# A change to a kernel

A Trainium2 kernel in raw Bass. Each change is traced through the code before it is run; then its result is given, and at the end why.

## The inputs

From the reference program:

~~~python
D_MODEL = 2048
BATCH = 1
SEQ = 256
DEPTH = 2
DEC_BATCH = 1
DEC_SEQ = 32
PAST_LEN = 128
CHUNK = 64
SUB = 16
N_MIXERS = 2
N_HG_LAYERS = (DEPTH + 1) // 2
N_MLA_LAYERS = DEPTH // 2
HG_EXPAND = 128
HG_HEADS = D_MODEL // HG_EXPAND
HG_DK = HG_EXPAND
HG_DV = D_MODEL // HG_HEADS
HG_DIM = HG_HEADS * HG_DK
MLA_HEADS = 16
Q_LORA = 512
KV_LORA = 512
NOPE_DIM = 128
ROPE_DIM = 64
V_DIM = 128
ROPE_BASE = 10000.0
Q_BLOCK = 128
D_FF = 5632
CONV_K = 3
EPS = 1e-6
kernel_name = 'hybrid_hgrn2_mla_convffn_stream_step'
F32 = jnp.float32
_drawn_inputs = setup_inputs
def setup_inputs(seed: int = 0) -> dict:
    key = jax.random.key(seed)
    ks = jax.random.split(key, 24)
    nrm = lambda k, shape, scale: jax.random.normal(k, shape, F32) * scale
    gain = lambda k, shape: 1.0 + 0.05 * jax.random.normal(k, shape, F32)
    return {
        'x_prompt': nrm(ks[0], (BATCH, SEQ, D_MODEL), 1.0),
        'x_sample': nrm(ks[1], (DEC_BATCH, DEC_SEQ, D_MODEL), 1.0),
        'state_hgrn': nrm(ks[2], (N_HG_LAYERS, DEC_BATCH, HG_HEADS, HG_DK, HG_DV), 0.5),
        'cache_ckv': nrm(ks[3], (N_MLA_LAYERS, DEC_BATCH, PAST_LEN, KV_LORA), 1.0),
        'cache_kpe': nrm(ks[4], (N_MLA_LAYERS, DEC_BATCH, PAST_LEN, ROPE_DIM), 1.0),
        'state_conv': nrm(ks[5], (DEPTH, DEC_BATCH, CONV_K - 1, 2 * D_FF), 1.0),
        'norm_w': gain(ks[6], (DEPTH, 4, D_MODEL)),
        'lb_logits': nrm(ks[7], (DEPTH + 1, HG_DIM), 0.1),
        'hgrn_w_in': nrm(ks[8], (N_HG_LAYERS, D_MODEL, 4 * HG_DIM), D_MODEL ** -0.5),
        'hgrn_gnorm_w': gain(ks[9], (N_HG_LAYERS, HG_DV)),
        'hgrn_w_out': nrm(ks[10], (N_HG_LAYERS, HG_HEADS * HG_DV, D_MODEL), (HG_HEADS * HG_DV) ** -0.5),
        'mla_w_down': nrm(ks[11], (N_MLA_LAYERS, D_MODEL, Q_LORA + KV_LORA + ROPE_DIM), D_MODEL ** -0.5),
        'mla_q_norm_w': gain(ks[12], (N_MLA_LAYERS, Q_LORA)),
        'mla_kv_norm_w': gain(ks[13], (N_MLA_LAYERS, KV_LORA)),
        'mla_w_uq': nrm(ks[14], (N_MLA_LAYERS, Q_LORA, MLA_HEADS * (NOPE_DIM + ROPE_DIM)), Q_LORA ** -0.5),
        'mla_w_ukv': nrm(ks[15], (N_MLA_LAYERS, KV_LORA, MLA_HEADS * (NOPE_DIM + V_DIM)), KV_LORA ** -0.5),
        'mla_w_out': nrm(ks[16], (N_MLA_LAYERS, MLA_HEADS * V_DIM, D_MODEL), (MLA_HEADS * V_DIM) ** -0.5),
        'ffn_w_in': nrm(ks[17], (DEPTH, D_MODEL, 2 * D_FF), D_MODEL ** -0.5),
        'ffn_conv_w': nrm(ks[18], (DEPTH, CONV_K, 2 * D_FF), CONV_K ** -0.5),
        'ffn_conv_b': nrm(ks[19], (DEPTH, 2 * D_FF), 0.02),
        'ffn_w_out': nrm(ks[20], (DEPTH, D_FF, D_MODEL), D_FF ** -0.5),
    }
def setup_inputs(seed=0):
    import zlib
    import numpy as np
    out = dict(_drawn_inputs(seed))
    spreads = {}
    factors = {}
    for name, (base, spread) in spreads.items():
        noise = np.random.default_rng([zlib.crc32(name.encode()), seed]).standard_normal(out[name].shape)
        drawn = base * np.exp(spread * noise) if base else spread * noise
        out[name] = __import__('jax').numpy.asarray(drawn.astype(out[name].dtype))
    for name, factor in factors.items():
        out[name] = (out[name] * factor).astype(out[name].dtype)
    return out
~~~

## The kernel

This version passes the check below. Parts that the changes do not touch are left out, as marked.

~~~python
import math
from contextlib import ExitStack
import concourse.bass as bass
from concourse import mybir
F32 = mybir.dt.float32
F32R = mybir.dt.float32r
U32 = mybir.dt.uint32
ALU = mybir.AluOpType
ACT = mybir.ActivationFunctionType
AX_X = mybir.AxisListType.X
P = 128
TP = 256
TS = 32
T = TP + TS
PAST = 128
TK = TP + PAST + TS
# ... lines 17 to 20 left out
LATENT = 4
# ... lines 22 to 27 left out
def trunk_program(nc, a):
# ... lines 29 to 34 left out
    SCALE = float(P + 64) ** -0.5
# ... lines 36 to 59 left out
    TILES = {name: tiles for name, _, _, tiles in order}
    def chunks_of(phase, i):
        return FIRST[phase] if phase in FIRST and isinstance(i, int) and i == 0 else CHUNKS[phase]
    class Chunk:
        def __init__(self, phase, i, k):
            n = len(CHUNKS[phase])
            at = chunk0[phase] + k
            self.first = isinstance(i, int) and at + i * n < RING
            self.slot = (at + (i * n if isinstance(i, int) else 0)) % RING
            assert isinstance(i, int) or n % RING == 0
            self.number = i * n + at
            if isinstance(i, int):
                self.load = (at + i * n) // RING
            else:
                self.load = i * (n // RING) + at // RING
# ... lines 75 to 77 left out
    with ExitStack() as ctx:
        def sb(name, shape, dt=F32):
            return ctx.enter_context(nc.sbuf_tensor(name, shape, dt))
        def sem(name):
            return ctx.enter_context(nc.semaphore(name))
        psum = [ctx.enter_context(nc.psum_tensor(f"bank{n}", [P, 512], F32)) for n in range(5)]
        scores3 = ctx.enter_context(nc.psum_tensor("bank5", [P, 3, 512], F32))
        psum += [scores3[:, n, :] for n in range(3)]
# ... lines 86 to 88 left out
        X = sb("X", [P, KT, T])
        h_hi = sb("h_hi", [P, max(KT * T, LATENT * (T + TK))], F32R)
        h_lo = sb("h_lo", [P, max(KT * T, LATENT * (T + TK))], F32R)
        taken = {"mixer": 0, "ffn": 0}
        with ExitStack() as mixer:
            def sbm(name, shape, dt=F32):
                taken["mixer"] += 4 * math.prod(shape[1:])
                return mixer.enter_context(nc.sbuf_tensor(name, shape, dt))
# ... lines 97 to 105 left out
        with ExitStack() as ffn:
            def sbf(name, shape, dt=F32):
                taken["ffn"] += 4 * math.prod(shape[1:])
                return ffn.enter_context(nc.sbuf_tensor(name, shape, dt))
# ... lines 110 to 115 left out
        Y = sb("Y", [P, max(KT, 16), T])
# ... lines 117 to 120 left out
        ident = sb("ident", [P, P])
# ... lines 122 to 130 left out
        lat_w = sb("lat_w", [P, 2, LATENT])
# ... lines 132 to 162 left out
        def split_hi(act, phase, i, k):
# ... lines 164 to 168 left out
            act.activation(w_hi[:, ch.slot, 0:n], raw[:, ch.slot, 0:n], ACT.Copy).then_inc(hi_done, 1)
# ... lines 170 to 175 left out
        def product(pe, out, ch, unit, rhs_hi, rhs_lo, start, stop):
            w = slice(unit * P, (unit + 1) * P)
# ... lines 178 to 180 left out
        def tile_chunks(phase, i, t):
            return [k for k, (tt, _, _) in enumerate(chunks_of(phase, i)) if tt == t]
# ... lines 183 to 188 left out
        def split_next(eng, split, phase, ks):
            if phase in NEXT:
                for k in ks:
                    split(eng, NEXT[phase], 0, k)
        def gemm_chunk(pe, phase, i, k, hi, lo, kt, ready=None):
# ... lines 194 to 197 left out
            bank = psum[(ch.tile + (i * TILES[phase] if isinstance(i, int) else 0)) % 4]
            for u in range(ch.units):
# ... lines 200 to 202 left out
                mm = product(pe, bank[:, 0:T], ch, u, hi[:, kk, :], lo[:, kk, :], kk == 0, kk == kt - 1)
# ... lines 204 to 206 left out
        def gemm_first(pe, phase, s):
# ... lines 208 to 212 left out
            for kk in range(a0.units):
                pe.wait_ge(h_ready, KT * s + kk + 1)
                for ch in (a0, a1):
                    mm = product(pe, psum[ch.tile][:, 0:T], ch, kk, H_HI[:, kk, :], H_LO[:, kk, :], kk == 0, False)
                    if kk == a0.units - 1:
                        mm.then_inc(chunk_done, 1)
            for k in range(2, 8):
                gemm_chunk(pe, phase, 0, k, H_HI, H_LO, KT, (h_ready, KT * s) if k == 4 else None)
                if k == 5:
                    pe.wait_ge(x_added, KT * (s + 1))
                    pe.matmul(psum[STAT][:, 0:T], ones[:], ssx[:], start=True, stop=True).then_inc(n_sum, 1)
        def gemm_late(pe, phase, part, hi, lo, done, counts):
            if part == 0:
                pe.wait_ge(evacuated, tile_number(phase, 0, 0))
            if part < 4:
                gemm_chunk(pe, phase, 0, part, hi, lo, KT)
            elif part < 8:
                ch = Chunk(phase, 0, part)
                pe.wait_ge(lo_done, ch.number + 1)
                if part == 4:
                    pe.wait_ge(done, counts[0])
                for kk in range(ch.start, KT - 2):
                    product(pe, psum[ch.tile][:, 0:T], ch, kk - ch.start, hi[:, kk, :], lo[:, kk, :], False, False)
            else:
                kk = KT - 2 + (part - 8)
                pe.wait_ge(done, counts[part - 7])
                for k in range(4, 8):
                    ch = Chunk(phase, 0, k)
                    mm = product(pe, psum[ch.tile][:, 0:T], ch, kk - ch.start, hi[:, kk, :], lo[:, kk, :], False, kk == KT - 1)
# ... lines 242 to 244 left out
        BL = 96
# ... lines 246 to 248 left out
        assert NB * BL == T and TP % BL == 64 and TS == 32
        class HG:
# ... lines 251 to 260 left out
            B = base[:, o + 6 * T:o + 7 * T]
# ... lines 262 to 270 left out
        names = ["scaled", "exps", "clamped", "logs", "sigmoids", "fgates", "keys", "gates", "logf", "decays", "ends_exp", "diffs",
                 "diffs_exp", "ke_ready", "pairs_ready", "v_turned", "v_tok", "k_turned", "k_tok", "levels_done",
                 "att_ready", "updates", "first_state", "second_state", "states", "zeroed", "o_raw", "o_squared", "o_summed", "o_logs", "o_rstd", "o_scaled",
                 "o_ready", "o_hi", "o_done", "s_loaded", "s_stored", "lb_ready"]
        S = {n: sem("h_" + n) for n in names}
        TR, SU, GS, OV = psum[4], psum[5], psum[6], psum[7]
        ENDS = [(0, BL), (BL, BL), (2 * BL, TP - 2 * BL), (TP, TS)]
# ... lines 278 to 301 left out
        def hgrn_act(act, j, gemm, main, tail):
# ... lines 303 to 305 left out
            if main:
# ... lines 307 to 309 left out
                act.activation(vfm[:], psum[2][:, 0:T], ACT.Copy).then_inc(evacuated, 1)
            hi(2); hi(3)
            if main:
                act.wait_ge(chunk_done, last_chunk(IN, r, 3))
                act.activation(graw[:], psum[3][:, 0:T], ACT.Copy).then_inc(evacuated, 1)
            if tail:
                act.wait_ge(S["k_turned"], t + 1)
                act.activation(ktok[0:BL, 0:2, :], TR[0:BL, 0:2 * P], ACT.Copy)
                act.activation(ktok[0:64, 2, :], TR[0:64, 2 * P:3 * P], ACT.Copy)
                act.activation(ktok[64:BL, 3, :], TR[64:BL, 2 * P:3 * P], ACT.Copy).then_inc(S["k_tok"], 1)
            hi(4)
            if main:
                act.wait_ge(S["scaled"], 4 * r + 4)
                act.activation(HG.EX[:, 0:T], HG.EX[:, 0:T], ACT.Exp, scale=-1.0)
                act.activation(HG.EX[:, T:2 * T], qraw[:], ACT.Exp, scale=-1.0)
                act.activation(HG.EX[:, 2 * T:3 * T], graw[:], ACT.Exp, scale=-1.0).then_inc(S["exps"], 1)
                act.wait_ge(S["clamped"], r + 1)
                act.activation(HG.SG, HG.EX, ACT.Ln, bias=1.0).then_inc(S["logs"], 1)
                act.wait_ge(S["logs"], r + 1)
                act.activation(HG.SG, HG.SG, ACT.Exp, scale=-1.0).then_inc(S["sigmoids"], 1)
# ... lines 330 to 334 left out
            if tail:
                act.wait_ge(S["o_raw"], t + 1)
                act.activation(o_sq, OV[:, 0:T], ACT.Square).then_inc(S["o_squared"], 1)
                act.wait_ge(S["states"], t + 1)
                for n, out in enumerate((a["o_hp"], a["o_hs"])):
# ... lines 340 to 343 left out
            if main:
                act.wait_ge(S["v_turned"], r + 1)
                act.activation(vtok[0:BL, :, :], TR[0:BL, 0:3 * P], ACT.Copy).then_inc(S["v_tok"], 1)
# ... lines 347 to 349 left out
                act.activation(HG.EB, HG.B, ACT.Exp)
                for n, (b0, bn) in enumerate(ENDS):
                    e = act.activation(HG.EE[:, b0:b0 + bn], HG.B[:, b0:b0 + bn], ACT.Exp, scale=-1.0,
                                       bias=HG.B[:, b0 + bn - 1:b0 + bn])
                e.then_inc(S["ends_exp"], 1)
            hi(7)
            if main:
                act.wait_ge(S["diffs"], r + 1)
                act.activation(HG.Z[:, 0:HG.ZN], HG.Z[:, 0:HG.ZN], ACT.Exp).then_inc(S["diffs_exp"], 1)
            if tail:
                act.wait_ge(S["o_summed"], t + 1)
                act.activation(LR, GS[:, 0:T], ACT.Ln, scale=1.0 / P, bias=eps[:, 0:1]).then_inc(S["o_logs"], 1)
                act.wait_ge(S["o_logs"], t + 1)
                act.activation(RSA, LR, ACT.Exp, scale=-0.5).then_inc(S["o_rstd"], 1)
            if gemm:
# ... lines 365 to 367 left out
                act.activation(HG.EX[:, 0:T], psum[0][:, 0:T], ACT.Copy).then_inc(evacuated, 1)
                act.wait_ge(chunk_done, last_chunk(IN, j, 1))
                act.activation(qraw[:], psum[1][:, 0:T], ACT.Copy).then_inc(evacuated, 1)
            if tail:
                act.wait_ge(S["o_ready"], t + 1)
                act.activation(o_hi[:, bass.ds(t, 1), :], on.unsqueeze(1), ACT.Copy).then_inc(S["o_hi"], 1)
        def hgrn_dve(dve, j, gemm, main, tail):
# ... lines 375 to 377 left out
            if tail:
# ... lines 379 to 382 left out
                dve.copy_predicated(att, ident[0:BL, 0:BL].bitcast(U32).unsqueeze(1).to_broadcast([BL, NB, BL]),
# ... lines 384 to 405 left out
            if tail:
                dve.wait_ge(S["updates"], t + 1)
                if not isinstance(t, int) or t > 0:
                    dve.wait_ge(S["s_stored"], 32 * t)
                    dve.wait_ge(S["o_raw"], t)
# ... lines 411 to 418 left out
                dve.scalar_tensor_tensor(out=s_new[:, 0, :], in0=s_mid[:, 1, :], scalar=HG.EB[:, TP - 1:TP],
# ... lines 420 to 473 left out
            if tail:
                dve.wait_ge(S["o_hi"], t + 1)
                dve.tensor_tensor(o_lo[:, bass.ds(t, 1), :], on.unsqueeze(1), o_hi[:, bass.ds(t, 1), :].bitcast(F32),
                                  ALU.subtract).then_inc(S["o_done"], 1)
        def hgrn_pe(pe, j, gemm, main, tail):
# ... lines 479 to 484 left out
            def late(k):
                gemm_late(pe, "hgrn_out", k, o_hi, o_lo, S["o_done"], (HEADS - 2, HEADS - 1, HEADS))
            mm(0); mm(1)
            if main:
# ... lines 489 to 491 left out
                for n in range(NB):
                    tr = pe.transpose(TR[0:BL, n * P:(n + 1) * P], vfm[:, n * BL:(n + 1) * BL], ident[:])
                tr.then_inc(S["v_turned"], 1)
# ... lines 495 to 505 left out
            if tail:
                pe.wait_ge(S["states"], t + 1)
                for n in range(NB):
                    c = n * BL
                    pe.matmul(OV[:, c:c + BL], vtok[0:BL, n, :], att[:, n, :], start=True, stop=(n == 0), skip_group_check=True)
                    if n == 1:
                        pe.matmul(OV[:, c:c + BL], s_mid[:, 0, :], qb[:, c:c + BL], start=False, stop=True, skip_group_check=True)
                    if n == 2:
                        pe.matmul(OV[:, c:TP], s_mid[:, 1, :], qb[:, c:TP], start=False, stop=False, skip_group_check=True)
                        ov = pe.matmul(OV[:, TP:T], s_old[:], qb[:, TP:T], start=False, stop=True, skip_group_check=True)
                ov.then_inc(S["o_raw"], 1)
# ... lines 517 to 522 left out
            if main:
                pe.wait_ge(S["ke_ready"], r + 1)
                pe.wait_ge(S["v_tok"], r + 1)
                for n in range(NB):
                    tr = pe.transpose(TR[0:BL, n * P:(n + 1) * P], ke[:, n * BL:(n + 1) * BL], ident[:])
                tr.then_inc(S["k_turned"], 1)
            mm(7)
            if main:
# ... lines 531 to 533 left out
                for n in range(NB):
                    out, c = scores3[0:BL, n, :], n * BL
                    pe.matmul(out[:, 0:BL + BL // 2], key[:, c:c + BL], qz[:, n, :], start=True, stop=True)
                    for l in range(1, NEAR):
                        z = z_level(l)[:, c:c + BL]
                        at = BL + l * (BL // 2)
                        pe.matmul(out[:, at:at + BL // 2], z, halves(z, 2 ** l)[1], start=True, stop=True)
# ... lines 541 to 548 left out
        def hgrn_pool(pool, j):
            for t, x in enumerate((HG.EX[:, 0:T], qraw, vfm, graw)):
# ... lines 551 to 578 left out
        def out_act(act, phase, i, t):
# ... lines 580 to 584 left out
            act.activation(yt[:, t % 4, :], psum[t % 4][:, 0:T], ACT.Copy).then_inc(evacuated, 1)
# ... lines 586 to 647 left out
        for s, (post, pre) in enumerate(stages):
# ... lines 649 to 653 left out
        def rstd(act, n, bank, out, width):
            act.wait_ge(n_sum, n + 1)
            act.activation(out, bank[:, 0:T], ACT.Ln, scale=1.0 / width, bias=eps[:, 0:1]).then_inc(n_log, 1)
            act.wait_ge(n_log, n + 1)
            act.activation(out, out, ACT.Exp, scale=-0.5).then_inc(n_rstd, 1)
# ... lines 659 to 661 left out
        def pre_stat_act(act, s):
            rstd(act, stat[s, "pre"], psum[STAT], RSB, D)
        def norm_act(act, s):
            post, pre = stages[s]
            load_set(act, EXP_LN_SET)
            if post:
                rstd(act, stat[s, "post"], psum[4], RSA, D)
            if pre:
                lb_, wb = pre
                for k in range(KT):
# ... lines 672 to 676 left out
                    act.activation(H_HI[:, k, :], X[:, k, :], ACT.Copy, scale=norm_w[:, lb_, wb, k:k + 1]).then_inc(n_hi, 1)
# ... lines 678 to 689 left out
        def norm_pe(pe, s):
# ... lines 691 to 693 left out
            pe.matmul(psum[4][:, 0:T], ones[:], ssq[:], start=True, stop=True).then_inc(n_sum, 1)
# ... lines 695 to 726 left out
        def ffn_act(act, layer, half, i, gemm, prev):
# ... lines 728 to 737 left out
            def evac(i, t):
# ... lines 739 to 743 left out
                act.activation(yt[:, t, :], psum[t][:, 0:T], ACT.Copy).then_inc(evacuated, 1)
# ... lines 745 to 747 left out
            def g_top(i, jj):
                act.wait_ge(prod_done, f_hid(layer, half, i, jj) + 1)
                act.activation(g_hi[:, bass.ds(i * 2 + jj, 1), :], prod[:, jj:jj + 1, :], ACT.Copy).then_inc(g_hi_done, 1)
# ... lines 751 to 769 left out
        def ffn_dve(dve, layer, half, i, gemm, prev):
# ... lines 771 to 792 left out
            def gated(i, jj):
                dve.wait_ge(silu_done, f_hid(layer, half, i, jj) + 1)
                dve.wait_ge(conv_done, f_tile(layer, half, i, 2 * jj + 1) + 5)
                dve.tensor_tensor(prod[:, jj, 0:TP], cv[:, 2 * jj, 0:TP], cv[:, 2 * jj + 1, 0:TP], ALU.mult)
                dve.tensor_tensor(prod[:, jj, TP:T], cv[:, 2 * jj, TP + 2:T + 2], cv[:, 2 * jj + 1, TP + 2:T + 2],
                                  ALU.mult).then_inc(prod_done, 1)
            def g_rest(i, jj):
                dve.wait_ge(g_hi_done, f_hid(layer, half, i, jj) + 1)
                at = bass.ds(i * 2 + jj, 1)
                dve.tensor_tensor(g_lo[:, at, :], prod[:, jj:jj + 1, :], g_hi[:, at, :].bitcast(F32),
# ... lines 803 to 820 left out
        def ffn_pool(pool, layer, half, i):
            phase = f"ffn_in{layer}{half}"
            for t in range(4):
                pool.wait_ge(evacuated, tile_number(phase, i, t) + 1)
                pool.wait_ge(conv_done, f_tile(layer, half, i, t) + 1)
                pool.tensor_tensor(ext[:, t, 2:2 + TP], yt[:, t, 0:TP], RSB[:, 0:TP], ALU.mult)
                pool.tensor_tensor(ext[:, t, 4 + TP:EXT], yt[:, t, TP:T], RSB[:, TP:T], ALU.mult).then_inc(f_scaled, 1)
                at = bass.ds(f_col(half, i, t), 1)
                pool.tensor_copy(ext[:, t:t + 1, 2 + TP:4 + TP], conv_old[:, layer, at, :])
                pool.wait_ge(f_scaled, f_tile(layer, half, i, t) + 5)
                new = ext[:, t, EXT - 2 * (TS + 2):EXT].rearrange("p (s c) -> p s c", c=TS + 2)[:, :, TS:TS + 2]
                pool.tensor_copy(conv_new[:, at, :].rearrange("p a (s c) -> p (a s) c", c=2), new).then_inc(rows_done, 1)
# ... lines 833 to 839 left out
        CK_HI = h_hi[:, 0:LATENT * TK].rearrange("p (k t) -> p k t", t=TK)
        CK_LO = h_lo[:, 0:LATENT * TK].rearrange("p (k t) -> p k t", t=TK)
        CQ_HI = h_hi[:, LATENT * TK:LATENT * (T + TK)].rearrange("p (k t) -> p k t", t=T)
        CQ_LO = h_lo[:, LATENT * TK:LATENT * (T + TK)].rearrange("p (k t) -> p k t", t=T)
        assert LATENT * TK <= UNITS * T
        cache = Y[:, 9:12, :].rearrange("p k t -> p (k t)")[:, 0:LATENT * PAST].rearrange("p (k t) -> p k t", t=PAST)
        kpe = Y[:, 12:14, :].rearrange("p k t -> p (k t)")[:, 0:TK]
        m = {n: sem("m_" + n) for n in [
            "cache_in", "squared", "summed", "lat_stat", "lat_log", "lat_rstd", "kv_scaled", "q_scaled", "kv_hi", "q_hi",
            "kv_ready", "cq_ready", "swapped_k", "kpe_parts", "kpe_ready", "out_dma",
            "swapped", "rope_parts", "q_ready", "scores", "masked", "maxes", "bounds", "probs", "recips", "normed",
            "v_turned", "v_tok", "p_turned", "p_tok", "o_raw", "o_hi", "o_done"]}
        qn = [qraw[:], graw[:]]
        qp = vfm[:]
        kn = [lev[:, n, 0:TK] for n in range(2)]
        values = row_tiles[:, 7:10, :].rearrange("p k t -> p (k t)")
        vf = [values[:, n * TK:(n + 1) * TK] for n in range(2)]
        qr = [key[:], row4]
        r1, r2 = row5, gate[:]
        vt = [g_f32 for g_f32 in (Y[:, 0:2, :].rearrange("p k t -> p (k t)")[:, 0:4 * P],
                                  Y[:, 2:4, :].rearrange("p k t -> p (k t)")[:, 0:4 * P])]
        PR = TP + P + PAST + TS
        pr = [Y[:, 4:6, :].rearrange("p k t -> p (k t)")[:, 0:PR], Y[:, 6:8, :].rearrange("p k t -> p (k t)")[:, 0:PR]]
        pt = [ktok[:, 0:3, :].rearrange("p a b -> p (a b)"), vtok[:].rearrange("p a b -> p (a b)")]
        pt_s = [s_new[:, 0, 0:2 * TS], s_new[:, 1, 0:2 * TS]]
        mx = sb("mx", [P, 2, 3])
        nb = sb("nb", [P, 2, 3])
# ... lines 867 to 873 stand in the diff
        def latent_rstd(act, n, bank, out):
            act.wait_ge(m["lat_stat"], n + 1)
            act.activation(out, bank[:, 0:T], ACT.Ln, scale=1.0 / (LATENT * P), bias=eps[:, 0:1]).then_inc(m["lat_log"], 1)
            act.wait_ge(m["lat_log"], n + 1)
            act.activation(out, out, ACT.Exp, scale=-0.5).then_inc(m["lat_rstd"], 1)
        def down_splits(eng, split, ks):
            for k in ks:
                split(eng, "down", 0, k)
        def down_act(act):
            down_splits(act, split_hi, to_split("down", 0, 0))
            pre_stat_act(act, 2)
            for t in range(4):
                split_hi(act, "down", 0, 8 + t)
                out_act(act, "down", 0, t)
            down_splits(act, split_hi, (12, 13))
            out_act(act, "down", 0, 4)
            down_splits(act, split_hi, (14, 15))
            latent_rstd(act, 0, psum[STAT], RSA)
            down_splits(act, split_hi, (16, 17))
            act.wait_ge(chunk_done, Chunk("down", 0, 13).number + 1)
            act.wait_ge(m["cache_in"], 16 * (LATENT + 2))
            act.activation(CK_HI[:, :, TP:TP + PAST], cache, ACT.Copy)
            act.wait_ge(m["kv_scaled"], LATENT)
            act.activation(CK_HI[:, :, 0:TP], Y[:, KV, 0:TP], ACT.Copy)
            act.activation(CK_HI[:, :, TP + PAST:TK], Y[:, KV, TP:T], ACT.Copy).then_inc(m["kv_hi"], 1)
            for t in range(5, 9):
                split_next(act, split_hi, "down", (t - 5,))
                out_act(act, "down", 0, t)
            latent_rstd(act, 1, psum[7], RSB)
            for k in range(LATENT):
                act.wait_ge(m["q_scaled"], k + 1)
                act.activation(CQ_HI[:, k, :], Y[:, k, :], ACT.Copy).then_inc(m["q_hi"], 1)
        def latent_scale(dve, n, ks, scaled):
            dve.wait_ge(m["lat_rstd"], n + 1)
            for k in ks:
                dve.scalar_tensor_tensor(out=Y[:, k, :], in0=Y[:, k, :], scalar=lat_w[:, k // LATENT, k % LATENT:k % LATENT + 1],
                                         in1=(RSB, RSA)[k // LATENT], op0=ALU.mult, op1=ALU.mult).then_inc(scaled, 1)
        def down_out_dve(dve, t):
            done = y_count["down"][0] + t
            y = Y[:, DOWN[t], :]
            dve.wait_ge(evacuated, tile_number("down", 0, t) + 1)
            dve.tensor_tensor(y, yt[:, t % 4, :], RSB, ALU.mult).then_inc(y_done, 1)
            if t == 0:
                return
            dve.wait_ge(y_done, done + 1)
            if t == 1 + LATENT:
                dve.wait_ge(m["lat_stat"], 1)
            if (t - 1) % LATENT == 0:
                dve.tensor_tensor(ssq[:], y, y, ALU.mult).then_inc(m["summed"], 1)
                return
            dve.tensor_tensor(sq[:], y, y, ALU.mult).then_inc(m["squared"], 1)
            dve.wait_ge(m["squared"], t - 1 - (t - 1) // LATENT)
            dve.wait_ge(m["summed"], t - 1)
# ... lines 927 to 934 stand in the diff
            for t in range(4):
                split_lo(dve, "down", 0, 8 + t)
                down_out_dve(dve, t)
            down_splits(dve, split_lo, (12, 13))
            down_out_dve(dve, 4)
            dve.wait_ge(m["swapped_k"], 1)
            dve.tensor_tensor(r1, Y[:, 2 * LATENT, :], cos[:], ALU.mult)
            dve.tensor_tensor(r2, psum[6][:, 0:T], sin[:], ALU.mult).then_inc(m["kpe_parts"], 1)
            dve.wait_ge(m["kpe_parts"], 1)
            dve.tensor_tensor(kpe[:, 0:TP], r1[:, 0:TP], r2[:, 0:TP], ALU.add)
            dve.tensor_tensor(kpe[:, TP + PAST:TK], r1[:, TP:T], r2[:, TP:T], ALU.add).then_inc(m["kpe_ready"], 1)
            down_splits(dve, split_lo, (14, 15))
            latent_scale(dve, 0, range(LATENT, 2 * LATENT), m["kv_scaled"])
            down_splits(dve, split_lo, (16, 17))
            dve.wait_ge(m["kv_hi"], 1)
            dve.tensor_tensor(CK_LO[:, :, TP:TP + PAST], cache, CK_HI[:, :, TP:TP + PAST].bitcast(F32), ALU.subtract)
            dve.tensor_tensor(CK_LO[:, :, 0:TP], Y[:, KV, 0:TP], CK_HI[:, :, 0:TP].bitcast(F32), ALU.subtract)
            dve.tensor_tensor(CK_LO[:, :, TP + PAST:TK], Y[:, KV, TP:T], CK_HI[:, :, TP + PAST:TK].bitcast(F32),
                              ALU.subtract).then_inc(m["kv_ready"], 1)
            for t in range(5, 9):
                split_next(dve, split_lo, "down", (t - 5,))
                down_out_dve(dve, t)
            latent_scale(dve, 1, range(LATENT), m["q_scaled"])
            for k in range(LATENT):
                dve.wait_ge(m["q_hi"], k + 1)
                dve.tensor_tensor(CQ_LO[:, k, :], Y[:, k, :], CQ_HI[:, k, :].bitcast(F32), ALU.subtract)\
                    .then_inc(m["cq_ready"], 1)
        def down_pe(pe):
            gemm_first(pe, "down", 2)
            for k in range(8, len(CHUNKS["down"])):
                gemm_chunk(pe, "down", 0, k, H_HI, H_LO, KT)
                if k == 8:
                    pe.wait_ge(y_done, y_count["down"][0] + 1)
                    pe.matmul(psum[6][:, 0:T], swap[:], Y[:, 2 * LATENT, :], start=True, stop=True).then_inc(m["swapped_k"], 1)
                if k == 11:
                    pe.wait_ge(m["summed"], LATENT)
                    pe.matmul(psum[STAT][:, 0:T], ones[:], ssq[:], start=True, stop=True).then_inc(m["lat_stat"], 1)
        def pair_tile(pe, j, t):
            k, n = (t // 2, t % 2) if t < 4 else (2, 0) if t == 4 else (3, t - 5)
            ch = Chunk(PAIR, j, k)
            if n == 0:
                pe.wait_ge(lo_done, ch.number + 1)
            pe.wait_ge(evacuated, tile_number(PAIR, j, t) - 2)
            width, hi, lo = (TK, CK_HI, CK_LO) if t < 4 else (T, CQ_HI, CQ_LO)
            for u in range(LATENT):
                mm = product(pe, psum[(t + 1) % 4][:, 0:width], ch, n * LATENT + u, hi[:, u, :], lo[:, u, :],
                             u == 0, u == LATENT - 1)
            if t in (1, 3, 4, 6):
                mm.then_inc(chunk_done, 1)
        def pair_evac(act, j, ts):
            dst = {0: kn[0], 1: kn[1], 2: vf[0], 3: vf[1], 4: qp, 5: qn[0], 6: qn[1]}
            for t in ts:
                act.wait_ge(chunk_done, Chunk(PAIR, j, {0: 0, 1: 0, 2: 1, 3: 1, 4: 2, 5: 3, 6: 3}[t]).number + 1)
                act.activation(dst[t], psum[(t + 1) % 4][:, 0:TK if t < 4 else T], ACT.Copy).then_inc(evacuated, 1)
        VT = (psum[0], psum[1])
        def pair_act(act, j, gemm, attn, ahead):
            r = j - 1
            def turned_probs(n):
# ... lines 993 to 1001 stand in the diff
                    act.activation(o_hi[:, bass.ds(2 * r + n, 1), :], (psum[6], psum[4])[n][:, 0:T].unsqueeze(1), ACT.Copy)\
                        .then_inc(m["o_hi"], 1)
            def hi(k):
                if ahead:
                    split_hi(act, PAIR, j + 1, k)
                else:
                    split_hi(act, "mla_out", 0, k + (0 if gemm else 4))
            def evac(*ts):
                if gemm:
                    pair_evac(act, j, ts)
            if attn:
                for n in range(2):
                    act.wait_ge(m["bounds"], 2 * r + n + 1)
                    for tile, (c0, cn) in enumerate(SPANS):
# ... lines 1016 to 1023 stand in the diff
            evac(2, 3)
            hi(1)
            turned_probs(1)
            evac(4)
            hi(2)
            out_hi(0)
            out_hi(1)
            evac(5, 6)
            if gemm:
# ... lines 1033 to 1039 stand in the diff
            def lo(k):
                if ahead:
                    split_lo(dve, PAIR, j + 1, k)
                else:
                    split_lo(dve, "mla_out", 0, k + (0 if gemm else 4))
            def out_lo(n):
                if attn:
                    dve.wait_ge(m["o_hi"], 2 * r + n + 1)
                    at = bass.ds(2 * r + n, 1)
                    dve.tensor_tensor(o_lo[:, at, :], (psum[6], psum[4])[n][:, 0:T].unsqueeze(1), o_hi[:, at, :].bitcast(F32),
                                      ALU.subtract).then_inc(m["o_done"], 1)
            if attn:
# ... lines 1052 to 1058 stand in the diff
                    z.then_inc(m["maxes"], 1)
                    dve.wait_ge(m["maxes"], 2 * r + n + 1)
                    dve.tensor_scalar(nb[:, n, :], mx[:, n, :], -SCALE, None, ALU.mult).then_inc(m["bounds"], 1)
                for n in range(2):
                    dve.wait_ge(m["probs"], 2 * r + n + 1)
                    dve.reciprocal(rc[:, n, :], sums[:, n, :]).then_inc(m["recips"], 1)
# ... lines 1065 to 1071 stand in the diff
            if gemm:
                dve.wait_ge(m["swapped"], j + 1)
                dve.tensor_tensor(r1, qp, cos[:], ALU.mult)
                dve.tensor_tensor(r2, psum[4][:, 0:T], sin[:], ALU.mult).then_inc(m["rope_parts"], 1)
                dve.wait_ge(m["rope_parts"], j + 1)
                for n in range(2):
                    h = slice(64 * n, 64 * n + 64)
                    z = dve.tensor_tensor(qr[n][h, :], r1[h, :], r2[h, :], ALU.add)
                z.then_inc(m["q_ready"], 1)
            out_lo(0)
            lo(2)
            out_lo(1)
            lo(3)
        def pair_pe(pe, j, gemm, attn, ahead):
            r = j - 1
            def turn(n):
                if attn:
                    pe.wait_ge(m["normed"], 2 * r + n + 1)
# ... lines 1090 to 1097 stand in the diff
                    pe.wait_ge(m["p_tok"], 2 * r + n + 1)
                    pe.wait_ge(m["v_tok"], 2 * r + 2)
                    if n == 1 and gemm:
                        pe.wait_ge(m["rope_parts"], j + 1)
                    bank = (psum[6], psum[4])[n]
                    v = [vt[n][:, c * P:(c + 1) * P] for c in range(3)]
                    pe.matmul(bank[:, 0:P], v[0], pt[n][:, 0:P], start=True, stop=True)
# ... lines 1105 to 1112 stand in the diff
                pe.wait_ge(m["v_tok"], HEADS)
                late(0)
                late(1)
                turn(0)
                late(2)
                turn(1)
                outputs(0)
                late(3)
                outputs(1)
                for part in range(4, 10):
                    late(part)
                return
            first = isinstance(j, int) and j == 0
            if first:
                pe.wait_ge(m["kv_ready"], 1)
            else:
                pe.wait_ge(m["v_tok"], 2 * j)
            pair_tile(pe, j, 0)
            pair_tile(pe, j, 1)
            if first:
                pe.wait_ge(m["summed"], 2 * LATENT)
                pe.matmul(psum[7][:, 0:T], ones[:], ssq[:], start=True, stop=True).then_inc(m["lat_stat"], 1)
            pair_tile(pe, j, 2)
            turn(0)
            pair_tile(pe, j, 3)
            turn(1)
            if first:
                pe.wait_ge(m["cq_ready"], LATENT)
            pair_tile(pe, j, 4)
            outputs(0)
            pe.wait_ge(evacuated, tile_number(PAIR, j, 4) + 1)
            pe.matmul(psum[4][:, 0:T], swap[:], qp, start=True, stop=True).then_inc(m["swapped"], 1)
            pair_tile(pe, j, 5)
            outputs(1)
            pair_tile(pe, j, 6)
# ... lines 1148 to 1155 stand in the diff
            if first:
# ... lines 1157 to 1171 stand in the diff
                step(eng, j, True, True, True)
            step(eng, PAIRS - 1, True, True, False)
            step(eng, PAIRS, False, True, False)
        y_out = sem("y_out")
        block = ctx.enter_context(nc.Block())
        @block.sync
        def _(sp):
            for k in range(len(CHUNKS[IN])):
                if k < 4:
                    n = KT // 4
                    sp.dma_start(X[:, k * n:(k + 1) * n, :], a["x"][:, k * n:(k + 1) * n, :]).then_inc(x_in[k], 16)
                ring_load(sp, a["w_hi_in"], IN, 0, k, chunks_of(IN, 0)[k][0])
            with sp.Fori(1, HEADS) as i:
                for k in range(len(CHUNKS[IN])):
                    ring_load(sp, a["w_hi_in"], IN, i, k, i * 4 + CHUNKS[IN][k][0])
            def load(w, phase, first):
                for k in range(len(CHUNKS[phase])):
                    t = chunks_of(phase, 0)[k][0]
                    ring_load(sp, w, phase, 0, k, first + (DOWN[t] if phase == "down" else t))
                if TRIPS[phase] == 1:
                    return
                with sp.Fori(1, TRIPS[phase]) as i:
                    for k in range(len(CHUNKS[phase])):
                        ring_load(sp, w, phase, i, k, i * TILES[phase] + (first + CHUNKS[phase][k][0]))
            load(a["w_ho"], "hgrn_out", 0)
            for layer in range(2):
                if layer == 1:
# ... lines 1199 to 1212 left out
        def _(pool):
            loads = [(lbl[:], a["lbl"]), (gnorm_w[:], a["gnorm_w"]), (ident[:], a["ident"]),
# ... lines 1215 to 1227 left out
            for layer in range(2):
                if layer == 1:
                    pool.wait_ge(h_ready, 3 * KT)
                    pool.dma_start(cache, a["cache"]).then_inc(m["cache_in"], 16 * LATENT)
                    for n in range(2):
                        pool.dma_start(kpe[64 * n:64 * n + 64, TP:TP + PAST], a["cache_kpe"]).then_inc(m["cache_in"], 16)
                    pool.wait_ge(m["kv_scaled"], LATENT)
                    pool.dma_start(a["o_ckv"], Y[:, LATENT:2 * LATENT, :]).then_inc(m["out_dma"], 16)
                    pool.wait_ge(m["kpe_ready"], 1)
                    pool.dma_start(a["o_kpe"][:, 0:TP], kpe[0:64, 0:TP]).then_inc(m["out_dma"], 16)
                    pool.dma_start(a["o_kpe"][:, TP:T], kpe[0:64, TP + PAST:TK]).then_inc(m["out_dma"], 16)
# ... lines 1239 to 1253 left out
        def _(act):
# ... lines 1255 to 1261 left out
            def first(act):
# ... lines 1263 to 1266 left out
                act.activation(lbt[:, 0:3, :], lbt[:, 0:3, :], ACT.Exp).then_inc(S["lb_ready"], 1)
                pre_stat_act(act, 0)
                act.wait_ge(chunk_done, last_chunk(IN, 0, 0))
                act.activation(HG.EX[:, 0:T], psum[0][:, 0:T], ACT.Copy).then_inc(evacuated, 1)
                act.wait_ge(chunk_done, last_chunk(IN, 0, 1))
                act.activation(qraw[:], psum[1][:, 0:T], ACT.Copy).then_inc(evacuated, 1)
# ... lines 1273 to 1286 left out
        def _(dve):
# ... lines 1288 to 1301 left out
                for n in range(1, NB):
                    z = dve.memset(carry[:, n * BL:n * BL + 1], 0.0)
                z.then_inc(S["zeroed"], 1)
                dve.wait_ge(S["zeroed"], 2)
                dve.tensor_tensor(lbt[:, 3, :], lbl[:, 0, :], lbl[:, 1, :], ALU.max).then_inc(steps, 1)
                dve.wait_ge(steps, 1)
                dve.tensor_tensor(lbt[:, 3, :], lbt[:, 3, :], lbl[:, 2, :], ALU.max).then_inc(steps, 1)
                dve.wait_ge(steps, 2)
                for n in range(3):
                    z = dve.tensor_tensor(lbt[:, n, :], lbl[:, n, :], lbt[:, 3, :], ALU.subtract)
                z.then_inc(S["lb_ready"], 1)
                dve.wait_ge(S["lb_ready"], 2)
                dve.tensor_tensor(lbt[:, 1, :], lbt[:, 1, :], lbt[:, 2, :], ALU.add).then_inc(steps, 1)
                dve.wait_ge(steps, 3)
                dve.tensor_tensor(lbt[:, 3, :], lbt[:, 0, :], lbt[:, 1, :], ALU.add).then_inc(steps, 1)
                dve.wait_ge(steps, 4)
                dve.reciprocal(lbt[:, 3, :], lbt[:, 3, :]).then_inc(steps, 1)
                dve.wait_ge(steps, 5)
                dve.tensor_tensor(lb[:], lbt[:, 0, :], lbt[:, 3, :], ALU.mult)
                dve.tensor_tensor(oml[:], lbt[:, 1, :], lbt[:, 3, :], ALU.mult).then_inc(steps, 1)
                dve.wait_ge(steps, 6)
            run_hgrn(dve, hgrn_dve, first)
            run_out_dve(dve, "hgrn_out")
            dve.wait_ge(S["s_stored"], 32 * HEADS)
            dve.memset(ext[:, :, 0:2], 0.0).then_inc(conv_done, 4)
            norm_dve(dve, 1)
            for layer in range(2):
# ... lines 1329 to 1334 stand in the diff
                    dve.memset(ext[:, :, 0:2], 0.0)
                for half in range(2):
                    run_ffn_in(dve, ffn_dve, layer, half)
                    run_out_dve(dve, f"ffn_out{layer}{half}")
                norm_dve(dve, 2 if layer == 0 else 4)
        @block.tensor
        def _(pe):
            pe.wait_ge(filled, 1)
            run_hgrn(pe, hgrn_pe, lambda e: (gemm_first(e, IN, 0), e.wait_ge(consts_in, 16 * 12)))
            run_out_pe(pe, "hgrn_out", o_hi, o_lo, KT, 8)
            norm_pe(pe, 1)
            for layer in range(2):
                if layer == 1:
                    down_pe(pe)
                    run_pairs(pe, pair_pe)
                    run_out_pe(pe, "mla_out", o_hi, o_lo, KT, 8)
                    norm_pe(pe, 3)
                for half in range(2):
                    if half == 0:
                        gemm_first(pe, f"ffn_in{layer}0", 2 * layer + 1)
                    run_out_pe(pe, f"ffn_in{layer}{half}", H_HI, H_LO, KT, 8 if half == 0 else 0)
                    run_out_pe(pe, f"ffn_out{layer}{half}", g_hi, g_lo, HF, 0, (g_done, ffn_base(layer, half) * HF))
                norm_pe(pe, 2 if layer == 0 else 4)
def kernel(x_prompt, x_sample, state_hgrn, cache_ckv, cache_kpe, state_conv, norm_w, lb_logits, hgrn_w_in, hgrn_gnorm_w,
           hgrn_w_out, mla_w_down, mla_q_norm_w, mla_kv_norm_w, mla_w_uq, mla_w_ukv, mla_w_out, ffn_w_in, ffn_conv_w,
           ffn_conv_b, ffn_w_out):
    import numpy as np
# ... lines 1362 to 1370 left out
    lora = LATENT * P
# ... lines 1372 to 1404 left out
    A["lat_w"] = np.stack([f(mla_q_norm_w)[0], f(mla_kv_norm_w)[0]]).reshape(2, LATENT, P).transpose(2, 0, 1)
    A["cache"] = rows(f(cache_ckv)[0, 0].T)
    A["cache_kpe"] = f(cache_kpe)[0, 0].T
    A["ident"] = np.eye(P, dtype=np.float32)
    p = np.arange(P)
    A["swap"] = (p[:, None] == (p ^ 32)[None]).astype(np.float32)
    pos = np.concatenate([np.arange(TP), PAST + np.arange(TS)]).astype(np.float32)
# ... lines 1412 to 1416 left out
    A["chunk_mask"] = np.concatenate([np.where(np.arange(P)[None] // 64 > q // 64, NEGATIVE, 0),
                                      np.where(np.arange(TP)[None] // 64 > (q + P) // 64, NEGATIVE, 0)], 1).astype(np.float32)
# ... lines 1419 to 1425 left out
    carry[:, [0, P, TP]] = 0
    A["carry"] = carry
    outs = {"o_y": (P, KT, T), "o_hp": (H, P, P), "o_hs": (H, P, P), "o_ckv": (P, LATENT, T), "o_kpe": (64, T),
# ... lines 1429 to 1441 left out
    kpe = got["o_kpe"].T
    conv = got["o_conv"].reshape(2, P, FT, 2, 2, 2).transpose(0, 4, 5, 3, 2, 1).reshape(2, 2, 2, 2 * FF)
    return (y[None, :TP], y[None, TP:], got["o_hp"][None, None], got["o_hs"][None, None],
            ckv[None, None, :TP], ckv[None, None, TP:], kpe[None, None, :TP], kpe[None, None, TP:],
            conv[:, 0][:, None], conv[:, 1][:, None])
~~~

## The check

Each version is built for the chip and then run in the instruction-level simulator with its race detector on. The run must end, and the outputs must be finite and agree with the reference within bounds. A version can fail by a data race, a semaphore race, a deadlock, NaN or inf, wrong values, a read of memory that it has not written, or a refusal by the build. The simulator fills memory that was never written with NaN and refuses most reads of bytes that still belong to an earlier tile.

## Change 1, to the kernel above

~~~diff
--- before.py
+++ after.py
@@ -867,7 +867,8 @@
         sums = sb("sums", [P, 2, 3])
         rc = sb("rc", [P, 2, 3])
         SC = [psum[5], psum[7]]
-        SS = psum[6]
+        SS = [psum[6], psum[4]]
+        LAST = slice(P - TS, P)
         SPANS = [(0, P), (P, TP)]
         PAIR = "pairs"
         KV, CQ = slice(LATENT, 2 * LATENT), slice(0, LATENT)
@@ -927,8 +928,6 @@
             dve.tensor_tensor(ssq[:], ssq[:], sq[:], ALU.add).then_inc(m["summed"], 1)
         def down_dve(dve):
             down_splits(dve, split_lo, to_split("down", 0, 0))
-            for n in range(2):
-                dve.memset(qr[n], 0.0)
             dve.memset(mx[:], 0.0)
             dve.memset(sums[:], 1.0).then_inc(filled, 1)
             dve.wait_ge(n_rstd, stat[2, "pre"] + 1)
@@ -993,9 +992,7 @@
                 if attn:
                     act.wait_ge(m["p_turned"], 2 * r + n + 1)
                     act.activation(pt[n], SC[n][:, 0:3 * P], ACT.Copy)
-                    act.activation(pt_s[n][:, 0:TS], SC[n][:, 3 * P:3 * P + TS], ACT.Copy)
-                    act.activation(pt_s[n][0:TS, TS:2 * TS], SC[n][0:TS, 3 * P + TS:3 * P + 2 * TS], ACT.Copy)\
-                        .then_inc(m["p_tok"], 1)
+                    act.activation(pt_s[n], SC[n][:, 3 * P:3 * P + 2 * TS], ACT.Copy).then_inc(m["p_tok"], 1)
             def out_hi(n):
                 if attn:
                     act.wait_ge(m["o_raw"], 2 * r + n + 1)
@@ -1016,8 +1013,8 @@
                         act.activation(pr[n][:, c0:c0 + cn], pr[n][:, c0:c0 + cn], ACT.Exp, bias=nb[:, n, tile:tile + 1],
                                        scale=SCALE, accum_out=sums[:, n, tile:tile + 1])
                 for n in range(2):
-                    act.activation(pr[n][0:TS, 3 * P:PR], SS[0:TS, n * 160:n * 160 + 160], ACT.Exp, bias=nb[0:TS, n, 2:3],
-                                   scale=SCALE, accum_out=sums[0:TS, n, 2:3]).then_inc(m["probs"], 1)
+                    act.activation(pr[n][LAST, 3 * P:PR], SS[n][LAST, 0:160], ACT.Exp, bias=nb[LAST, n, 2:3],
+                                   scale=SCALE, accum_out=sums[LAST, n, 2:3]).then_inc(m["probs"], 1)
             evac(0, 1)
             hi(0)
             turned_probs(0)
@@ -1033,7 +1030,7 @@
                 for n in range(2):
                     act.wait_ge(m["v_turned"], 2 * j + n + 1)
                     act.activation(vt[n][:, 0:3 * P], VT[n][:, 0:3 * P], ACT.Copy)
-                    act.activation(vt[n][0:TS, 3 * P:4 * P], VT[n][0:TS, 3 * P:4 * P], ACT.Copy).then_inc(m["v_tok"], 1)
+                    act.activation(vt[n][LAST, 3 * P:4 * P], VT[n][LAST, 3 * P:4 * P], ACT.Copy).then_inc(m["v_tok"], 1)
             hi(3)
         def pair_dve(dve, j, gemm, attn, ahead):
             r = j - 1
@@ -1052,7 +1049,7 @@
                 dve.wait_ge(m["scores"], 2 * r + 2)
                 for n in range(2):
                     dve.tensor_tensor(pr[n][:, 0:3 * P], SC[n][:, 0:3 * P], chunk_mask[:], ALU.add).then_inc(m["masked"], 1)
-                    dve.tensor_reduce(mx[0:TS, n, 2:3], SS[0:TS, n * 160:n * 160 + 160], AX_X, ALU.max)
+                    dve.tensor_reduce(mx[LAST, n, 2:3], SS[n][LAST, 0:160], AX_X, ALU.max)
                     dve.wait_ge(m["masked"], 2 * r + n + 1)
                     for tile, (c0, cn) in enumerate(SPANS):
                         z = dve.tensor_reduce(mx[:, n, tile:tile + 1], pr[n][:, c0:c0 + cn], AX_X, ALU.max)
@@ -1065,7 +1062,7 @@
                     dve.wait_ge(m["recips"], 2 * r + n + 1)
                     for tile, (c0, cn) in enumerate(SPANS):
                         dve.tensor_scalar(pr[n][:, c0:c0 + cn], pr[n][:, c0:c0 + cn], rc[:, n, tile:tile + 1], None, ALU.mult)
-                    dve.tensor_scalar(pr[n][0:TS, 3 * P:PR], pr[n][0:TS, 3 * P:PR], rc[0:TS, n, 2:3], None, ALU.mult)\
+                    dve.tensor_scalar(pr[n][LAST, 3 * P:PR], pr[n][LAST, 3 * P:PR], rc[LAST, n, 2:3], None, ALU.mult)\
                         .then_inc(m["normed"], 1)
             lo(0)
             lo(1)
@@ -1090,8 +1087,8 @@
                     bank = SC[n]
                     for c in range(3):
                         pe.transpose(bank[:, c * P:(c + 1) * P], pr[n][:, c * P:(c + 1) * P], ident[:])
-                    pe.transpose(bank[:, 3 * P:3 * P + TS], pr[n][0:TS, 3 * P:4 * P], ident[0:TS, 0:TS])
-                    pe.transpose(bank[0:TS, 3 * P + TS:3 * P + 2 * TS], pr[n][0:TS, 4 * P:PR], ident[0:TS, 0:TS])\
+                    pe.transpose(bank[:, 3 * P:3 * P + TS], pr[n][:, 3 * P:4 * P], ident[:, LAST])
+                    pe.transpose(bank[:, 3 * P + TS:3 * P + 2 * TS], pr[n][:, PR - P:PR], ident[:, LAST])\
                         .then_inc(m["p_turned"], 1)
             def outputs(n):
                 if attn:
@@ -1105,8 +1102,7 @@
                     pe.matmul(bank[:, P:TP], v[0], pt[n][:, P:2 * P], start=True, stop=False)
                     pe.matmul(bank[:, P:TP], v[1], pt[n][:, 2 * P:3 * P], start=False, stop=True)
                     pe.matmul(bank[:, TP:T], v[2], pt_s[n][:, 0:TS], start=True, stop=False)
-                    pe.matmul(bank[:, TP:T], vt[n][0:TS, 3 * P:4 * P], pt_s[n][0:TS, TS:2 * TS], start=False,
-                              stop=True).then_inc(m["o_raw"], 1)
+                    pe.matmul(bank[:, TP:T], vt[n][:, 3 * P:4 * P], pt_s[n][:, TS:2 * TS], start=False, stop=True).then_inc(m["o_raw"], 1)
             def late(part):
                 gemm_late(pe, "mla_out", part, o_hi, o_lo, m["o_done"], (HEADS - 2, HEADS - 1, HEADS))
             if not gemm:
@@ -1148,8 +1144,8 @@
             for n in range(2):
                 pe.wait_ge(evacuated, tile_number(PAIR, j, 3 + n) + 1)
                 for c in range(4):
-                    w = P if c < 3 else TS
-                    tr = pe.transpose(VT[n][0:w, c * P:(c + 1) * P], vf[n][:, c * P:c * P + w], ident[:])
+                    at = c * P if c < 3 else TK - P
+                    tr = pe.transpose(VT[n][:, c * P:(c + 1) * P], vf[n][:, at:at + P], ident[:])
                 tr.then_inc(m["v_turned"], 1)
             pe.wait_ge(m["q_ready"], j + 1)
             pe.wait_ge(evacuated, tile_number(PAIR, j, 6) + 1)
@@ -1157,15 +1153,18 @@
                 pe.wait_ge(m["kpe_ready"], 1)
                 pe.wait_ge(m["cache_in"], 16 * (LATENT + 2))
             if attn:
-                pe.wait_ge(m["o_done"], 2 * r + 1)
+                pe.wait_ge(m["o_done"], 2 * r + 2)
+            parts = [(0, P, slice(0, P), slice(0, P)), (P, 3 * P, slice(P, TP), slice(0, TP)),
+                     (0, TK - TP, slice(T - P, T), slice(TP, TK))]
             for n in range(2):
-                for c0, q0, k0, kn_ in ((0, 0, 0, P), (P, P, 0, TP)):
-                    out = SC[n][:, c0:c0 + kn_]
-                    pe.matmul(out, qn[n][:, q0:q0 + P], kn[n][:, k0:k0 + kn_], start=True, stop=False)
-                    pe.matmul(out, qr[n][:, q0:q0 + P], kpe[:, k0:k0 + kn_], start=False, stop=True)
-                out = SS[0:TS, n * 160:n * 160 + 160]
-                pe.matmul(out, qn[n][:, TP:T], kn[n][:, TP:TK], start=True, stop=False)
-                pe.matmul(out, qr[n][:, TP:T], kpe[:, TP:TK], start=False, stop=True).then_inc(m["scores"], 1)
+                for bank, (c0, c1, qs, ks) in zip((SC[n], SC[n], SS[n]), parts):
+                    pe.matmul(bank[:, c0:c1], qn[n][:, qs], kn[n][:, ks], start=True, stop=False, skip_group_check=True)
+            for part, (c0, c1, qs, ks) in enumerate(parts):
+                for n in range(2):
+                    bank, h = (SC, SC, SS)[part][n], slice(64 * n, 64 * n + 64)
+                    sc = pe.matmul(bank[:, c0:c1], qr[n][h, qs], kpe[h, ks], start=False, stop=True, skip_group_check=True)
+                    if part == 2:
+                        sc.then_inc(m["scores"], 1)
         def run_pairs(eng, step):
             step(eng, 0, True, False, True)
             with eng.Fori(1, PAIRS - 1) as j:
@@ -1329,6 +1328,9 @@
                 if layer == 1:
                     down_dve(dve)
                     dve.wait_ge(m["out_dma"], 48)
+                    for n in range(2):
+                        dve.memset(vt[n][0:P - TS, 3 * P:4 * P], 0.0)
+                        dve.memset(pr[n][0:P - TS, 3 * P:PR], 0.0)
                     run_pairs(dve, pair_dve)
                     run_out_dve(dve, "mla_out")
                     norm_dve(dve, 3)
~~~

### Trace

1. Hunks in the diff's order.
 - Names: `SS` becomes two banks, `[psum[6], psum[4]]`; `LAST = slice(96, 128)` is new.
 - `down_dve`: the memsets of `qr[n]` go.
 - `turned_probs`: one copy of `SC[n][:, 384:448]` into `pt_s[n]`.
 - ACT exps: `pr[n][LAST, 384:544]` from `SS[n][LAST, 0:160]`, with `nb` and `sums` on `LAST`.
 - `vt[n][LAST, 384:512]` copied from `VT[n][LAST, ...]`.
 - DVE: the max reads `SS[n][LAST, 0:160]`, and the scaling of `pr` moves to `LAST`.
 - PE `turn`: two transposes over 128 rows, using `ident[:, LAST]`.
 - `outputs`: the last matmul contracts over 128 rows.
 - V transposes: block 3 starts at `TK - P` = 288.
 - Scores: `o_done` wait 2r+2, a `parts` list, three `start=True` matmuls per head, then six K=64 matmuls with `start=False`.
 - Before `run_pairs`: memsets of rows 0:96 of `vt[n]` cols 384:512 and of `pr[n]` cols 384:544.

2. `SS` geometry. Part 2 is `(0, 160, slice(160, 288), slice(256, 416))`. The output is [128, 160] and row 96+s is query 256+s, so `LAST` picks the 32 sample queries. Rows 0:96 hold other queries and are never read. A width of 160 fp32 fits one bank.

3. Are the `qr` rows without a memset read? The only matmul on them is `qr[n][h, qs]` with `h = slice(64 * n, 64 * n + 64)`. DVE writes exactly `qr[n][h, :]` before `q_ready`, and PE waits `q_ready >= j + 1`. `kpe[h, ks]` is written on all 128 partitions by the two adds, and its cache columns by two DMAs at partitions 0 and 64. PE waits for `kpe_ready` and 16·6 of `cache_in` when `first`. This closes.

4. Softmax of the sample rows. `mx` is filled with 0 and `sums` with 1 on all rows, so `nb` and `rc` are finite on rows 0:96 of column 2. On `LAST`, max, bound, exp, sum and scale all use partitions 96:128, which start at a quadrant boundary. ACT waits for `bounds` and PE for `normed`. This closes.

5. Probability transposes. `in.T @ ident[:, LAST]` gives [128, 32], selecting rows 96:128 of `pr`. The first takes columns 384:512, sample keys 0:128. The second takes `PR - P` = 416 to 544, sample keys 32:160, with the new keys in rows 96:128. Shapes agree with `out = in.T @ identity`; the Trainium skill does not say that the identity must be square. Rows 0:96 hold the memset zeros, so no unwritten bytes enter.

6. V side. `vf[:, 288:416]` transposed puts keys 384:416 in rows 96:128, and ACT copies only those into `vt[n][LAST, 384:512]`. Rows 0:96 are zero, so duplicated keys in `pt_s` rows 0:96 contribute 0 and rows 96:128 pair correctly. All 128 rows of `pt_s` are written by the widened copy before `p_tok`.

7. Can the new memsets hit live data? `vt` lies in Y tiles 0:4. The last ACT readers are the `CQ_HI` copies, waited for by `q_hi` 4; the DVE readers precede on the same queue. `pr` lies in tiles 4:8, whose ACT reader is covered by `kv_hi`, and whose output DMA is covered by `out_dma >= 48`. ACT's later writes to `vt` touch other columns or other partitions. PE's first reads follow `normed` and `v_tok`, and `normed` comes from DVE after the memsets. Closed.

8. `psum[6]` and `psum[4]` reuse. Step j's scores write both banks. Earlier content is O of heads 0 and 1, last read by `out_lo(0)` and `out_lo(1)`; `o_done >= 2r + 2` covers both. At j=1, r=0: the wait is 2, and DVE raises it after `o_hi` 2, raised after `o_raw` 2 from `outputs(1)` earlier in PE's step. No cycle. The rope product in `psum[4]` is read before `q_ready`, also waited. Reading side: the next overwrite of `psum[6]` waits for `p_tok`, after ACT's exps; the `psum[4]` swap waits for tile 4's evacuation, after the same exps in ACT order. DVE's max precedes `bounds`. Closed.

9. Row tiles. K=64 matmuls alternate between rows 0:64 into banks 5, 5, 6 and rows 64:128 into banks 7, 7, 4. Could two row tiles meet in one bank? The PSUM page of the Trainium skill makes that an error for one bank and quadrant; here each row tile keeps its own banks, so it does not arise. Both `scores` increments come in part 2, one per head, so 2r+2 still means all done.

10. Accumulation bits. The first loop for n=0 issues, in order:
 - `psum[5][:, 0:128]` with `start=True` (part 0),
 - `psum[5][:, 128:384]` with `start=True` (part 1),
 - `psum[6][:, 0:160]` with `start=True` (part 2).
 Then part 0 runs `pe.matmul(bank[:, 0:128], qr..., start=False)`. Does the bit of columns 0:128 survive? The Trainium skill's PSUM page says a first matmul clears the written-bits of the whole 2 KiB bank on the quadrants it writes, not only its columns. Part 1 writes all four quadrants of bank 5, so the bits of columns 0:128 are clear when the rope matmul arrives. A clear bit means overwrite: the nope product is replaced by `qr·kpe`.

11. Compare the former order: part 0's start and its accumulation came before part 1's start, so every accumulation found its bits set. In the new order part 1 is the last start in banks 5 and 7, so columns 128:384 add properly; part 2 is alone in its bank and adds properly. Only columns 0:128 of `SC[0]` and `SC[1]` lose a term. `skip_group_check=True` is given on all of these calls, so the group check is not what stops it; the chip raises no error for it.

12. Effect. For prompt queries 0:128, in every head of every pair j = 0..7, scores hold only the 64-dimension rope part; the 128-dimension nope part is lost. The values stay finite: the mask, max, exp and reciprocal work on whatever scores stand there. The softmax weights are substantially different, and they reach `o_hi`, `mla_out`, X and the y output. The first trip, a middle trip and the last run the same statements, so no schedule avoids it.

13. Weighing. Waits, memsets, `LAST` slices, zero rows and row tiles all close. The square-identity question of step 5 is a small residual for a build refusal. The certain fault is two open groups in one bank, with the second start clearing the first group's bits. Forecast: the kernel builds, ends, and gives finite but wrong prompt outputs.

Verdict before the run: it gives wrong values (chance of passing: 4 in 100).

### Result

The version failed with a data race.

~~~text
RaceCondition: Single-core race (core 0)
WRITE(Y) without proper synchronization with prior op READ(Y) which is DVE instruction #1920, but this WRITE is only synchronized with DVE instructions through #1918.
Prior Instruction I-6813 : DVE TensorTensor wait:S[m_q_hi]>=2 out=[dt.float32r@h_lo_set+1952:[[4608, 128], [1, 288]]] in=[dt.float32@Y_set+288:[[4608, 128], [1, 288]], dt.float32@h_hi_set+1952:[[4608, 128], [1, 288]]] op=AluOpType.subtract  update:S[m_cq_ready]++1
Current Instruction I-6819 : DVE Memset wait:S[m_out_dma]>=48 out=[dt.float32@Y_set+384:[[4608, 96], [1, 128]]] mode=Const constant=0 
~~~

## Trying a fix

The message sets the new DVE `Memset` at Y+384, width 128 (`vt[0]`, columns 384:512 of Y), against DVE #1920, the `CQ_LO` subtract with k=1, which reads Y+288 to 576. The memset is synchronized only through #1918. Step 7 let queue order cover this pair, but `out_dma >= 48` says nothing of that read's completion. `vt[1]` starts at 576+384=960, inside tile 3, read with k=3. The change's memsets set it off. The repair must wait for all four subtracts: `cq_ready >= LATENT`, before the loop, which also covers the earlier `CK_LO` reads under `pr`. Step 10's fault stands too: part 1's start clears the bits of part 0's open group. Each part's rope matmuls must precede the next part's start; the head pairs remain.

~~~diff
--- before.py
+++ after.py
@@ -1157,8 +1157,8 @@
             parts = [(0, P, slice(0, P), slice(0, P)), (P, 3 * P, slice(P, TP), slice(0, TP)),
                      (0, TK - TP, slice(T - P, T), slice(TP, TK))]
-            for n in range(2):
-                for bank, (c0, c1, qs, ks) in zip((SC[n], SC[n], SS[n]), parts):
+            for part, (c0, c1, qs, ks) in enumerate(parts):
+                for n in range(2):
+                    bank = (SC, SC, SS)[part][n]
                     pe.matmul(bank[:, c0:c1], qn[n][:, qs], kn[n][:, ks], start=True, stop=False, skip_group_check=True)
-            for part, (c0, c1, qs, ks) in enumerate(parts):
                 for n in range(2):
                     bank, h = (SC, SC, SS)[part][n], slice(64 * n, 64 * n + 64)
@@ -1329,4 +1329,5 @@
                     down_dve(dve)
                     dve.wait_ge(m["out_dma"], 48)
+                    dve.wait_ge(m["cq_ready"], LATENT)
                     for n in range(2):
                         dve.memset(vt[n][0:P - TS, 3 * P:4 * P], 0.0)
~~~

`cq_ready` rises once per subtract, so four means that every DVE read under the memsets has completed; its increments need only ACT's `q_hi`, so no cycle arises. Each score group now receives its rope term before another start touches its bank, and `scores` still rises twice per step. The remaining risk is a second hidden race in Y or the banks, or the 32-column identity in simulation; the earlier waits appear to cover the rest. Chance of passing: 84 in 100.

The patched version stopped with an error in the simulator.

~~~text
ValueError: I-12669: in transpose mode, the moving operand (rhs / identity) has 32 elements per partition, fewer than its 128 partitions. The simulator supports that only with bfloat16 data and 128 partitions in it and in out, the one case measured on a chip; otherwise give it as many elements per partition as partitions
~~~

### A second try, on top of the first

The message comes from a different fault, and no race is reported now: the run passed the memsets and the earlier trace point, and stopped at I-12669, a transpose that the race had hidden. Step 5 judged it legal and step 13 weighed only a build refusal. Both sample transposes in `turn` give `ident[:, LAST]` as moving operand: `LAST` is 96:128, so 32 elements on 128 partitions, in fp32. The former code used `ident[0:TS, 0:TS]`, 32 by 32. The change's slices set it off. The repair needs the same selection, `in.T @ ident[:, LAST]`, without transpose mode. A square identity would give 128 columns each, and only 128 remain after 3·P in the bank. A plain fp32 `matmul` keeps all 128 rows, both [128, 32] outputs and the widened copy. The V transposes use full `ident[:]`.

~~~diff
--- before.py
+++ after.py
@@ -1088,6 +1088,6 @@
                     for c in range(3):
                         pe.transpose(bank[:, c * P:(c + 1) * P], pr[n][:, c * P:(c + 1) * P], ident[:])
-                    pe.transpose(bank[:, 3 * P:3 * P + TS], pr[n][:, 3 * P:4 * P], ident[:, LAST])
-                    pe.transpose(bank[:, 3 * P + TS:3 * P + 2 * TS], pr[n][:, PR - P:PR], ident[:, LAST])\
+                    pe.matmul(bank[:, 3 * P:3 * P + TS], pr[n][:, 3 * P:4 * P], ident[:, LAST], start=True, stop=True)
+                    pe.matmul(bank[:, 3 * P + TS:3 * P + 2 * TS], pr[n][:, PR - P:PR], ident[:, LAST], start=True, stop=True)\
                         .then_inc(m["p_turned"], 1)
             def outputs(n):
~~~

An ordinary matmul may stream 32 columns over 128 rows, and each output group opens and closes in one instruction, so cleared bits elsewhere in the bank harm nothing: the transposed blocks' data stay. Rows 0:96 of `pr` are zero and finite, so no NaN spreads. `p_turned` keeps its single increment. The risks left are rounding of the fp32 product with the identity, which should be negligible, and a fault later in the pairs not yet reached. Chance of passing: 86 in 100.

The patched version passed the check.

The passing run confirms the `cq_ready` wait and the plain matmuls against the check; it was not run on a chip. Together they cure the two faults that the messages report. The reordered scores were never tested alone, and the six K=64 matmuls now stand as three pairs. "must precede" is too strong: part 1 could also begin with `start=False`. So is "without transpose mode": `ident[LAST, LAST]` over rows `LAST` is square and gives 32 columns, not the 128 that the try gives for a square identity, though this was untried.

## Why change 1 failed

The race detector orders an earlier VectorE instruction only through a wait or an explicit drain; queue order is not enough, as its message shows. Before the change, PE's wait on `cq_ready`, ahead of the V transposes, stood between the subtracts' reads and ACT's writes to `vt`.

The second fault's rule comes from the simulator's message: in transpose mode the moving operand needs as many elements per partition as it has partitions, except for bfloat16 data with 128 partitions in it and in the output. The former 32 by 32 identity kept that rule. An ordinary fp32 matmul is not bound by it, and multiplying by the selected identity columns forms the same [128, 32] blocks. The message is a limit of what the simulator supports and does not show that a chip would give wrong blocks for the narrow transpose.

Whether a chip is harmed by the race is unclear. The Trainium skill's VectorE page measures stale data for a read after a write on that engine. This pair is a write after a read, and two further subtracts stand between its two instructions.

The trace in hindsight. Step 7 went wrong. It closed the overlap with "the DVE readers precede on the same queue", taking issue order on DVE for completion. It had found the right bytes and the right ACT readers through `q_hi`, but never asked which wait covers the subtracts' own reads. Step 13's claim that waits and memsets close falls with it, and so does its forecast that the kernel runs to its end.

Step 5 also went wrong. It checked the output shapes of the two transposes by `ident[:, LAST]` and looked for a rule that the identity be square, but left the simulator out; step 13 then weighed only a refusal by the build. The kernel built, and the simulator refused the narrow moving operand once the race was gone.

Steps 10 to 12 name a further fault, part 1's `start=True` clearing the bits of columns 0:128 before their rope term. The PSUM page supports this, but no run showed it: the race stopped the failing version, and both patches already had the new order. The patched version finishes part 0's group before part 1's start, so that fault is absent from it.

To carry over. When a new VectorE write is placed over a buffer that earlier VectorE instructions still read, find the semaphore those reads increment and check that the writer is ordered after its last count, by its own wait or through a chain of other waits, or that an explicit drain stands between; an earlier place in the same queue did not satisfy this race detector.
